# A change to a kernel

A Trainium2 kernel in raw Bass. Each change is traced through the code before it is run; then its result is given, and at the end why.

## The inputs

From the reference program:

~~~python
D_MODEL = 1024
BATCH = 1
SEQ = 128
DEPTH = 1
DEC_BATCH = 1
DEC_SEQ = 1024
PAST_LEN = 128
F32 = jnp.float32
GRID_W = 64
EPS = 1e-6
NEG = -1e30
M_HEADS = 4
M_WIDTH = D_MODEL // 2
M_DH = M_WIDTH // M_HEADS
M_CHUNK = 64
A_HEADS = 8
A_KV = 2
A_REP = A_HEADS // A_KV
A_DH = (D_MODEL // 2) // A_HEADS
WINDOW = 128
BLOCK = 128
ROPE_BASE = 10000.0
IN_SIZES = (M_WIDTH, M_WIDTH, M_WIDTH, M_WIDTH, 4 * M_HEADS, A_HEADS * A_DH, A_KV * A_DH, A_KV * A_DH)
IN_COLS = 4 * M_WIDTH + 4 * M_HEADS + (A_HEADS + 2 * A_KV) * A_DH
N_KEYS = 128
N_EXPERTS = N_KEYS * N_KEYS
P_HEADS = 8
P_DKEY = 256
P_HALF = P_DKEY // 2
P_TOPK = 16
P_TOKBLK = 128
kernel_name = 'hybrid_mlstm_swa_peer_diffusion_step'
_drawn_inputs = setup_inputs
def setup_inputs(seed: int = 0) -> dict:
    key = jax.random.key(seed)
    ks = jax.random.split(key, 28)
    def nrm(k, shape, s=1.0):
        return (s * jax.random.normal(k, shape)).astype(F32)
    gate_base = jnp.tile(jnp.repeat(jnp.array([0.0, 3.0], F32), M_HEADS), 2)
    return {
        'x_prompt': nrm(ks[0], (BATCH, SEQ, D_MODEL)),
        'x_sample': nrm(ks[1], (DEC_BATCH, DEC_SEQ, D_MODEL)),
        'c': nrm(ks[2], (DEC_BATCH, D_MODEL)),
        'cache_attn_k': nrm(ks[3], (DEC_BATCH, DEPTH, PAST_LEN, A_KV, A_DH)),
        'cache_attn_v': nrm(ks[4], (DEC_BATCH, DEPTH, PAST_LEN, A_KV, A_DH)),
        'state_mlstm_C': nrm(ks[5], (DEC_BATCH, DEPTH, 2, M_HEADS, M_DH, M_DH)),
        'state_mlstm_n': nrm(ks[6], (DEC_BATCH, DEPTH, 2, M_HEADS, M_DH)),
        'state_mlstm_m': nrm(ks[7], (DEC_BATCH, DEPTH, 2, M_HEADS)),
        'c_ctx': nrm(ks[8], (D_MODEL,)),
        'w_ada': nrm(ks[9], (DEPTH, D_MODEL, 6 * D_MODEL), D_MODEL ** -0.5),
        'b_ada': nrm(ks[10], (DEPTH, 6 * D_MODEL), 0.01),
        'norm1_g': 1.0 + nrm(ks[11], (DEPTH, D_MODEL), 0.05),
        'norm2_g': 1.0 + nrm(ks[12], (DEPTH, D_MODEL), 0.05),
        'w_in': nrm(ks[13], (DEPTH, D_MODEL, IN_COLS), D_MODEL ** -0.5),
        'b_gates': gate_base + nrm(ks[14], (DEPTH, 4 * M_HEADS), 0.5),
        'mh_norm_g': 1.0 + nrm(ks[15], (DEPTH, M_WIDTH), 0.05),
        'q_norm_g': 1.0 + nrm(ks[16], (DEPTH, A_DH), 0.05),
        'k_norm_g': 1.0 + nrm(ks[17], (DEPTH, A_DH), 0.05),
        'sink_logits': nrm(ks[18], (DEPTH, A_HEADS)),
        'w_out': nrm(ks[19], (DEPTH, D_MODEL, D_MODEL), D_MODEL ** -0.5),
        'peer_w_q': nrm(ks[20], (DEPTH, D_MODEL, P_HEADS * P_DKEY), D_MODEL ** -0.5),
        'peer_sub_a': nrm(ks[21], (DEPTH, N_KEYS, P_HALF), P_HALF ** -0.5),
        'peer_sub_b': nrm(ks[22], (DEPTH, N_KEYS, P_HALF), P_HALF ** -0.5),
        'peer_u': nrm(ks[23], (DEPTH, N_EXPERTS, D_MODEL), D_MODEL ** -0.5),
        'peer_v': nrm(ks[24], (DEPTH, N_EXPERTS, D_MODEL), P_HEADS ** -0.5),
    }
def setup_inputs(seed=0):
    import zlib
    import numpy as np
    out = dict(_drawn_inputs(seed))
    spreads = {}
    factors = {'state_mlstm_C': 5.638,
     'state_mlstm_n': 8.0,
     'state_mlstm_m': 8.0,
     'mh_norm_g': 3.198,
     'q_norm_g': 7.988,
     'sink_logits': 44.354}
    for name, (base, spread) in spreads.items():
        noise = np.random.default_rng([zlib.crc32(name.encode()), seed]).standard_normal(out[name].shape)
        drawn = base * np.exp(spread * noise) if base else spread * noise
        out[name] = __import__('jax').numpy.asarray(drawn.astype(out[name].dtype))
    for name, factor in factors.items():
        out[name] = (out[name] * factor).astype(out[name].dtype)
    return out
~~~

## The kernel

This version passes the check below. Parts that the changes do not touch are left out, as marked.

~~~python
from contextlib import ExitStack
from itertools import chain
import numpy as np
import concourse.bass as bass
from concourse import mybir
ALU = mybir.AluOpType
ACT = mybir.ActivationFunctionType
AX = mybir.AxisListType
F32 = mybir.dt.float32
U32 = mybir.dt.uint32
P = 128
D = 1024
KD = D // P
TILES = 9
COND = 2
MH, MW = 4, 512
AH, AKV, ADH = 8, 2, 64
QKH = AH + AKV
PH, TOPK = 8, 16
SLOTS = PH * TOPK
GROUP = 8
NSIDE = 2 * PH
# ... lines 23 to 27 left out
NEG = -1e30
C1 = P + 1
NC = 2
TOKS = P // NC
# ... lines 32 to 35 left out
    def __init__(self, eng, sem, per=0, t=0, tick=None):
        self.eng, self.sem, self.base, self.k, self.tick = eng, sem, t * per, 0, tick
    def link(self, ins):
        self.k += 1
        ins.then_inc(self.sem, 1)
        self.eng.wait_ge(self.sem, self.base + self.k)
        if self.tick is not None:
            self.eng.sem_inc(self.tick, 1)
def conditioning(nc, g, io):
    GROUPS = 3
    GC = ADA // GROUPS
    STRIPS = 4
    CH = GC // STRIPS
    RING = 4
    with ExitStack() as ctx:
        def sb(name, shape, dt=F32):
            return ctx.enter_context(nc.sbuf_tensor(name, shape, dt))
        def sem(name):
            return ctx.enter_context(nc.semaphore(name))
# ... lines 55 to 59 left out
        sel2 = sb("ada_sel2", [COND, COND, P])
# ... lines 61 to 64 left out
        acc = [ctx.enter_context(nc.psum_tensor(f"ada_acc{j}", [P, CH], F32)) for j in range(GROUPS)]
# ... lines 66 to 80 left out
        s_const = sem("ada_const_done")
        s_col = sem("ada_cols_done")
# ... lines 83 to 85 left out
        with nc.Block() as block:
            @block.sync
            def _(sp):
# ... lines 89 to 102 left out
                sp.wait_ge(s_gst, 32 * COND)
            @block.scalar
            def _(act):
# ... lines 106 to 108 left out
                act.activation(silu[:], cond[:], ACT.Exp, scale=-1.0).then_inc(s_exp, 1)
# ... lines 110 to 116 left out
                act.activation(g.rstd[:], g.rstd[:], ACT.Sqrt).then_inc(s_rt, 1)
            @block.gpsimd
            def _(pool):
# ... lines 120 to 135 stand in the diff
                pe.wait_ge(s_small, 48)
                for grp in range(GROUPS):
                    for k in range(KD):
                        c = grp * KD + k
                        pe.wait_ge(s_w[c % RING], 16 * (c // RING + 1))
                        for s in range(STRIPS):
                            mm = pe.matmul(acc[grp][32 * s:32 * s + COND, :], silu[:, k, :], wbuf[c % RING][:, s * CH:(s + 1) * CH],
                                           start=(k == 0), stop=False)
                        mm.then_inc(s_mm, 1)
                    if grp == 0:
                        pe.wait_ge(s_const, 1)
# ... lines 147 to 156 left out
                mm.then_inc(s_col, 1)
# ... lines 158 to 168 left out
            def _(dve):
# ... lines 170 to 174 left out
                dve.tensor_tensor(silu[:], silu[:], cond[:], ALU.mult).then_inc(s_silu, 1)
                dve.wait_ge(s_sq, TILES)
                dve.tensor_scalar(g.rstd[:], ss[:], 1.0 / D, EPS, ALU.mult, ALU.add).then_inc(s_ms, 1)
                dve.wait_ge(s_rt, 1)
                c.link(dve.reciprocal(g.rstd[:], g.rstd[:]))
                for grp in range(GROUPS):
                    dve.wait_ge(s_grp, grp + 1)
                    for s in range(STRIPS):
                        o = grp * GC + s * CH
                        dve.tensor_copy(mod[:, o:o + CH], acc[grp][32 * s:32 * s + COND, :]).then_inc(s_mod, 1)
                dve.wait_ge(s_col, 1)
# ... lines 186 to 199 left out
def gate_logs(act, g, t, s_in):
    act.wait_ge(s_in, t + 1)
    act.activation(g.soft[:], g.lf[:, bass.ds(t * P, P)], ACT.Abs).then_inc(g.s_soft, 1)
    act.wait_ge(g.s_soft, t * 3 + 1)
    act.activation(g.soft[:], g.soft[:], ACT.Exp, scale=-1.0).then_inc(g.s_soft, 1)
    act.wait_ge(g.s_soft, t * 3 + 2)
    act.activation(g.soft[:], g.soft[:], ACT.Ln, bias=1.0).then_inc(g.s_soft, 1)
def gate_rows(dve, g, t, c, both=None):
    cols = bass.ds(t * P, P)
# ... lines 209 to 220 left out
    end = bass.ds(t * P + P - 1, 1)
# ... lines 222 to 236 left out
def project_in(nc, g, io):
    with ExitStack() as ctx:
        def sb(name, shape, dt=F32):
            return ctx.enter_context(nc.sbuf_tensor(name, shape, dt))
        def sem(name):
            return ctx.enter_context(nc.semaphore(name))
        def psum(name):
            return ctx.enter_context(nc.psum_tensor(name, [P, 512], F32))
# ... lines 245 to 291 left out
        with nc.Block() as block:
# ... lines 293 to 398 left out
            def _(act):
                def scaled(t, par, cnd):
                    act.wait_ge(s_xT, t + 1)
                    for k in range(4, KD):
                        last = act.activation(hT[par][:, k, :], xTp[1][:, (k - 4) * P:(k - 3) * P], ACT.Identity,
# ... lines 404 to 449 left out
            def _(dve):
# ... lines 451 to 455 left out
                for d in range(2):
                    dve.memset(g.rows[d][:], 0.0).then_inc(s_pad, 1)
                for d in range(2):
                    last = dve.tensor_copy(g.sel[32 * d:32 * d + MH], g.ident[32 * d:32 * d + MH, 32 * d:32 * d + MH].unsqueeze(2)
                                           .to_broadcast([MH, MH, P]))
                last.then_inc(s_pad, 1)
                dve.wait_ge(s_pad, 7)
                def scaled(t, par, cnd):
                    dve.wait_ge(s_xT, t + 1)
                    for k in range(4):
                        last = dve.tensor_scalar(hT[par][:, k, :], xTp[0][:, k * P:(k + 1) * P], g.scale[:, 0, k, cnd:cnd + 1],
                                                 g.shift[:, 0, k, cnd:cnd + 1], ALU.mult, ALU.add)
                    last.then_inc(s_hT0, 1)
                def tile(t, par, first=False, seed=False, last=False):
# ... lines 470 to 483 left out
                    dve.tensor_scalar(rms[:], rms[:], 1.0 / ADH, EPS, ALU.mult, ALU.add).then_inc(s_rt_in, 1)
# ... lines 485 to 487 left out
                    dve.tensor_tensor(heads[:, 0:NK], heads[:, 0:NK], g10[:], ALU.mult).then_inc(s_normed, 1)
# ... lines 489 to 522 left out
                tile(TILES - 1, 0, last=True)
def mix_and_experts(nc, g, io):
    GROUP = 8
    DEPTH = GROUP // NC
    PAIRS = SLOTS // NC
    SUBS = 15
# ... lines 529 to 534 stand in the diff
    STEPS = TURN + 45
    WQ = 2
    STREAMED = 3
    HALF = NSIDE // 2 * P
    FILL = 8
    LOW = -3.0e38
    def tiles(t):
        return (t, 0 if t == 0 else TILES - t)
    START = (SUBS, 0, 17)
    DENSE = (36, 28, 0)
    def start(t):
# ... lines 546 to 551 stand in the diff
        if k < TURN + 22:
            return int(k % 3 == 0)
        return 1 + k % 2
# ... lines 555 to 585 left out
    with ExitStack() as ctx:
        def sb(name, shape, dt=F32, **kw):
            return ctx.enter_context(nc.sbuf_tensor(name, shape, dt, **kw))
        def sem(name):
            return ctx.enter_context(nc.semaphore(name))
        def psum(name, shape=(P, 512)):
            return ctx.enter_context(nc.psum_tensor(name, list(shape), F32))
        def ml(name, shape, dt=F32):
            return g.state.enter_context(nc.sbuf_tensor(name, shape, dt))
        rfix = [ml(f"ml_rfix{d}", [P, P]) for d in range(2)]
        qkT = [ml(f"ml_qkT{d}", [P, 2 * MH, P]) for d in range(2)]
        kk = [ml(f"ml_k{d}", [P, MH, P]) for d in range(2)]
        v1 = [ml(f"ml_v{d}", [P, MH, C1]) for d in range(2)]
        cols = [ml(f"ml_cols{d}", [P, 5, MH]) for d in range(2)]
        ew = [ml(f"ml_e{d}", [P, MH, P]) for d in range(2)]
        num = [ml(f"ml_num{d}", [P, MH, C1]) for d in range(2)]
# ... lines 602 to 607 stand in the diff
        gate2 = sb("fx_gate2", [P, D])
        h2r = [[sb(f"fx_h2_0_{i}", [P, D]) for i in range(NC)], h2r1]
        wsel = sb("fx_weighted_pick", [P, 2 * FILL, TOKS])
# ... lines 611 to 618 left out
        sc = sb("rt_scores", [P, NSIDE, P])
# ... lines 620 to 626 left out
        val = sb("rt_val", [P, NSIDE, TOPK])
        idx = sb("rt_idx", [P, NSIDE, TOPK], U32)
# ... lines 629 to 634 left out
        ab = sb("rt_ab", [P, 2, SLOTS])
        gsum = sb("rt_gsum", [P, PH])
        gex = sb("rt_gexp", [P, PH, TOPK])
# ... lines 638 to 644 stand in the diff
            ckT = esb("at_cache_kT", [P, P])
            cv = esb("at_cache_v", [P, AKV * ADH])
            sink = esb("at_sink", [P, AH])
            nsink = esb("at_sink_negated", [P, AH])
            mhg = esb("at_mh_g", [P, KD // 2])
            gate1 = esb("at_gate1", [P, D])
            s = [esb(f"at_s{i}", [P, 4 * P]) for i in range(2)]
            pT = [esb(f"at_pT{i}", [P, 4 * P]) for i in range(2)]
            nmx = esb("at_negmax", [P, AH])
            rs = esb("at_sum", [P, AH])
            es = esb("at_sink_exp", [P, AH])
            hq = esb("at_h_square", [P, MW])
# ... lines 657 to 663 left out
        w_q = sb("rt_w_q", [P, KD, 2 * D], side="right")
        acc = [psum(f"fx_acc{i}") for i in range(2)]
# ... lines 666 to 669 left out
        eP = acc[0][:].rearrange("p (h n) -> p h n", n=P)
        oE = acc[0][:].rearrange("p (h n) -> p h n", n=256)
        R = [x[:].rearrange("p (h n) -> p h n", n=256) for x in (acc[1], qP[0], qP[1])]
        misc = cP[:].rearrange("p h n -> p (h n)")
        qP0, cP0 = ST, aP[:].rearrange("p (h n) -> p h n", n=P)
        s_in = sem("ml_state_cleared")
        s_ld = [sem(f"ml_load{d}") for d in range(2)]
        s_r = sem("ml_rfix_ready")
        s_col = sem("ml_colT_done")
        s_cols = sem("ml_cols_ready")
# ... lines 680 to 685 stand in the diff
        s_t = sem("ml_inter_scaled")
        s_o = sem("ml_intra_done")
        s_n = sem("ml_num_ready")
# ... lines 689 to 696 left out
        s_const = sem("fx_const_ready")
# ... lines 698 to 732 left out
        s_hTe = sem("rt_h2T_ready")
        s_h2p = sem("rt_h2_turned")
        s_h2a = sem("fx_h2_rows_act")
# ... lines 736 to 742 stand in the diff
        s_qt = sem("rt_query_turned")
        s_qT = sem("rt_qT_ready")
        s_c = sem("rt_scores_done")
# ... lines 746 to 760 left out
        with nc.Block() as block:
            @block.sync
            def _(sp):
                def load_head(t):
# ... lines 765 to 767 left out
                    if t in (0, 1, 2, TILES - 1):
                        if t:
                            sp.wait_ge(s_nm, t * AH)
                        sp.dma_start(mask[:], io.att_mask[t]).then_inc(s_mk, 16)
# ... lines 772 to 780 left out
                def mixer(t):
                    for k in range(SUBS):
# ... lines 783 to 793 left out
                            if t == 0:
                                sp.dma_start(gate1[:], g.gate_dram[1]).then_inc(s_g1, 16)
# ... lines 796 to 806 stand in the diff
                            sp.wait_ge(s_route, t)
                            sp.wait_ge(s_x1o, t * 16 + 16)
# ... lines 809 to 815 stand in the diff
                    sp.wait_ge(s_x1o, t * 16 + 16)
                    sp.dma_start(h2r[t % 2][0][:], g.x1_dram[t]).then_inc(s_xi, 16)
                def store_y(t):
                    sp.wait_ge(s_out, t + 1)
                    sp.dma_start(io.y[t], h2r[t % 2][0][:]).then_inc(s_st, 16)
                def begin():
                    for d in range(2):
                        sp.wait_ge(s_hst[d], 16 * TILES)
                    sp.dma_start(gate2[:], g.gate_dram[COND]).then_inc(s_g2, 16)
                def load_cell(u):
                    t, d = divmod(u, 2)
                    ti = tiles(t)[d]
# ... lines 828 to 830 left out
                    sp.dma_start(qkT[d][:].rearrange("p h n -> p (h n)"), g.qkT_dram[ti]).then_inc(s_ld[d], 16)
                    sp.dma_start(kk[d][:].rearrange("p h n -> p (h n)"), g.kv_dram[ti, :, 0:MW]).then_inc(s_ld[d], 16)
                    sp.dma_start(v1[d][:, :, 0:P], g.kv_dram[ti, :, MW:2 * MW].rearrange("p (h n) -> p h n", h=MH)
                                 ).then_inc(s_ld[d], 16)
                def mlstm():
                    for u in range(UNITS + 1):
                        if 0 < u < UNITS - 1:
                            load_cell(u + 1)
                        if u in (1, 2):
                            d = u - 1
                            end = P - 1 if d == 0 else 0
                            sp.wait_ge(s_cn, 4 * u)
                            sp.dma_start(io.new_c[d], cs[d][:]).then_inc(s_so[d], 16)
                            sp.dma_start(io.new_m[d], g.mx[32 * d:32 * d + MH, end:end + 1]).then_inc(s_so[d], 16)
                            sp.wait_ge(s_so[d], 32)
                            sp.dma_start(cs[d][:], io.c0[d]).then_inc(s_so[d], 16)
# ... lines 847 to 849 left out
                def pair(t, r):
                    if t and r == 2:
                        load_x1(t - 1)
                    if t == 1 and r == 4:
                        sp.wait_ge(s_gated, 2)
                        sp.dma_start(gate2[:], g.gate_dram[COND + 1]).then_inc(s_g2, 16)
                    if t and r == 12:
                        store_y(t - 1)
                    if t == STREAMED - 1 and r == start(t):
                        sp.wait_ge(s_qd, NSIDE * STREAMED)
                        sp.wait_ge(s_x1o, TILES * 16)
                        for half in range(2):
                            part = slice(half * HALF, (half + 1) * HALF)
                            for k in range(KD):
                                sp.dma_start(w_q[:, k, part], io.w_q[k * P:(k + 1) * P, part]).then_inc(s_wqr[half], 16)
                load_cell(0)
                load_cell(1)
                for cg in range(AKV):
                    half = slice(cg * ADH, (cg + 1) * ADH)
# ... lines 869 to 874 left out
                load_head(0)
                sp.dma_start(x1[:], io.x[0]).then_inc(s_x, 16)
# ... lines 877 to 883 stand in the diff
                store_y(TILES - 1)
                sp.wait_ge(s_st, TILES * 16)
            @block.gpsimd
            def _(pool):
                c = Count(pool, s_pool)
                def mixer(t):
                    for k in range(SUBS):
                        if k == 4:
                            pool.wait_ge(s_hl, t * 32 + 32)
                            c.link(pool.tensor_tensor(hs, hs, hq[:], ALU.add))
                            pool.tensor_tensor(hq[:], hs, hs, ALU.mult).then_inc(s_hs, 1)
                        if k == 8:
# ... lines 896 to 899 left out
                            pool.tensor_tensor(hs, hs, sg[:], ALU.mult).then_inc(s_mixm, 1)
# ... lines 901 to 914 left out
                def turn_rows(u):
                    t, d = divmod(u, 2)
                    ti = tiles(t)[d]
                    if u >= 2:
                        pool.wait_ge(s_col, u - 1)
                    if u == UNITS - 2:
                        pool.wait_ge(g.s_rows, TILES)
                    if u == 3:
                        pool.wait_ge(g.s_rows, TILES + 1)
                    pool.tensor_copy(rfix[d][:], g.rows[d][:, ti * P:ti * P + P]).then_inc(s_r, 1)
                def divided(u):
# ... lines 926 to 929 left out
                    pool.tensor_tensor(hd[d][:].rearrange("p (h n) -> p h n", h=MH), num[d][:, :, 0:P],
                                       den[d][:].unsqueeze(2).to_broadcast([P, MH, P]), ALU.mult).then_inc(s_hd, 1)
                def mlstm():
                    for d in range(2):
                        pool.memset(v1[d][:, :, P:C1], 1.0)
                        last = pool.memset(cs[d][:], 0.0)
                    last.then_inc(s_in, 1)
                    turn_rows(0)
                    for u in range(UNITS + 1):
                        t, d = divmod(u, 2)
                        if u < UNITS:
                            pool.wait_ge(s_cols, u + 1)
                            pool.wait_ge(s_ld[d], t * 48 + 48)
# ... lines 943 to 948 stand in the diff
                            divided(u - 1)
                        yield
                        yield
                def begin():
                    pool.wait_ge(s_hd, UNITS)
# ... lines 954 to 962 left out
                pool.iota(iota[:], pattern=[[1, TOPK]], base=0, channel_multiplier=0,
                          allow_small_or_imprecise_dtypes=True).then_inc(s_const, 1)
                drive(begin, pair, mixer, route, mlstm)
            @block.tensor
            def _(pe):
                def mixer(t):
# ... lines 969 to 979 left out
                    def turn(h):
# ... lines 981 to 1032 left out
                def route(t):
                    qq = qP if t else qP0
                    cc = cP if t else cP0
# ... lines 1036 to 1043 stand in the diff
                        if k == 0 and half == 0:
                            pe.wait_ge(s_hTe, t * 2 + 2)
                        if k == 0 and half:
# ... lines 1047 to 1050 left out
                        mm.then_inc(s_qd, 1)
                    def turn(half):
                        pe.wait_ge(s_qs, t * 2 + half + 1)
                        for j in range(8):
                            mm = pe.transpose(qq[j // 4][:, (j % 4) * P:(j % 4 + 1) * P], qs[:, j * P:(j + 1) * P], g.ident[:])
# ... lines 1056 to 1071 left out
                    def rows(cg):
# ... lines 1073 to 1097 left out
                def mlstm():
                    pe.wait_ge(s_in, 1)
                    for u in range(UNITS + 1):
                        if u == UNITS:
# ... lines 1102 to 1105 left out
                        t, d = divmod(u, 2)
                        ti = tiles(t)[d]
                        end = P - 1 if d == 0 else 0
                        side = slice(32 * d, 32 * d + MH)
# ... lines 1110 to 1127 stand in the diff
                            pe.wait_ge(s_cn, u * 4)
                        if t == 1:
                            pe.wait_ge(s_so[d], 48)
                        for p in range(2):
                            for j in range(2):
                                h = 2 * p + j
                                mm = pe.matmul(R[p][:, j, 0:C1], qkT[d][:, h, :], cs[d][:, h, :], start=True, stop=True)
                            mm.then_inc(s_i, 1)
                        pe.wait_ge(s_e, u + 1)
                        for h in range(MH):
                            mm = pe.matmul(eP[:, h, :], qkT[d][:, MH + h, :], qkT[d][:, h, :], start=True, stop=True)
# ... lines 1139 to 1156 left out
                def begin():
                    pe.wait_ge(s_hd, UNITS)
# ... lines 1159 to 1169 left out
                pe.wait_ge(s_const, 2)
                drive(begin, pair, mixer, route, mlstm)
            @block.scalar
            def _(act):
                def mixer(t):
                    cnd = min(t, 1)
                    for k in range(SUBS):
# ... lines 1177 to 1184 left out
                        if k == 7:
                            act.wait_ge(s_dif, t + 1)
                            act.activation(es[:], es[:], ACT.Exp).then_inc(s_es, 1)
# ... lines 1188 to 1197 left out
                def route(t):
                    qq = qP if t else qP0
                    cc = cP[:] if t else cP0
                    for k in range(STEPS):
# ... lines 1202 to 1214 left out
                        if k == 4:
                            act.wait_ge(s_xT, t + 1)
                            cnd = min(t, 1)
                            for j in range(4, KD):
                                last = act.activation(hq2T[:, j, :], qq[1][:, (j - 4) * P:(j - 3) * P], ACT.Identity,
                                                      bias=g.shift[:, 1, j, cnd:cnd + 1], scale=g.scale[:, 1, j, cnd:cnd + 1])
                            last.then_inc(s_hTe, 1)
                        if ROWS < k <= ROWS + NC:
# ... lines 1223 to 1226 left out
                            act.activation(h2r[t % 2][cg][:, 512:D], qq[1][:], ACT.Copy).then_inc(s_h2a, 1)
                        half, j = divmod(k - TURN, 11)
                        if half in (0, 1) and j == 8:
                            act.wait_ge(s_qd, t * NSIDE + (half + 1) * KD)
                            for b in range(2):
                                last = act.activation(qs[:, b * 512:(b + 1) * 512], qq[b][:], ACT.Copy)
                            last.then_inc(s_qs, 1)
# ... lines 1234 to 1243 left out
                        if k == TURN + 40:
                            act.wait_ge(s_gd, t + 1)
                            act.activation(gex[:], gex[:], ACT.Exp).then_inc(s_ge, 1)
                        yield
                def store_h(u):
                    t, d = divmod(u, 2)
                    act.wait_ge(s_hd, u + 1)
                    act.dma_start(g.h_dram[d, tiles(t)[d]], hd[d][:]).then_inc(s_hst[d], 16)
                def mlstm():
                    for u in range(UNITS + 1):
                        if u == UNITS:
# ... lines 1255 to 1262 left out
                        act.wait_ge(s_col, u + 1)
                        if u >= 2:
# ... lines 1265 to 1272 stand in the diff
                            act.wait_ge(s_o, u * 2 - 2)
                        for h in range(MH):
                            last = act.activation(ew[d][:, h, :], eP[:, h, :], ACT.Exp, bias=cols[d][:, 0, h:h + 1])
                        last.then_inc(s_e, 1)
                        yield
                        for p in range(2):
                            act.wait_ge(s_i, u * 2 + (p + 1))
                            for j in range(2):
                                h = 2 * p + j
                                last = act.activation(num[d][:, h, :], R[p][:, j, 0:C1], ACT.Copy,
                                                      scale=cols[d][:, 1, h:h + 1])
                            last.then_inc(s_t, 1)
# ... lines 1285 to 1290 left out
                def pair(t, r):
# ... lines 1292 to 1297 left out
                    for i in range(sl.start, sl.stop):
                        last = act.activation(wsel[:, i, :], wsel[:, i, :], ACT.Copy, scale=gelu[:, i:i + 1])
                    last.then_inc(s_diag, 1)
                drive(begin, pair, mixer, route, mlstm)
            @block.vector
            def _(dve):
                ca = Count(dve, s_att)
                cr = Count(dve, s_mid)
                def mixer(t):
# ... lines 1307 to 1317 left out
                    for k in range(SUBS):
                        if 5 <= k < 5 + KD // 2 and t == 0:
                            j = k - 5
                            dve.wait_ge(s_wo, 16 * KD)
                            dve.tensor_scalar(w_out[:, j, :], w_out[:, j, :], mhg[:, j:j + 1], None, ALU.mult).then_inc(s_wom, 1)
# ... lines 1323 to 1329 left out
                        if k == 5:
                            dve.wait_ge(s_hs, t + 1)
                            ca.link(dve.tensor_reduce(hr[:], hq[:].rearrange("p (h n) -> p h n", h=MH), AX.X, ALU.add))
                            dve.tensor_scalar(hr[:], hr[:], 1.0 / P, EPS, ALU.mult, ALU.add).then_inc(s_hm, 1)
# ... lines 1334 to 1363 left out
                def top16(c, rows, src, left, v, ix):
                    lo, end = rows[0], rows[-1]
# ... lines 1366 to 1385 left out
                def route(t):
# ... lines 1387 to 1389 left out
                    for k in range(STEPS):
# ... lines 1391 to 1396 left out
                        if k == 4:
                            dve.wait_ge(s_xT, t + 1)
                            for j in range(4):
                                last = dve.tensor_scalar(hq2T[:, j, :], qq[0][:, j * P:(j + 1) * P], g.scale[:, 1, j, cnd:cnd + 1],
# ... lines 1401 to 1412 left out
                def choose(t):
# ... lines 1414 to 1438 left out
                    HH = PH // 2
                    h3 = flat.rearrange("p (q b) -> p q b", b=TOPK)
                    h4 = flat.rearrange("p (h a b) -> p h a b", h=HH, b=TOPK)
                    for side in range(2):
                        for half in range(2):
                            part = slice(half * HH * TOPK, (half + 1) * HH * TOPK)
# ... lines 1445 to 1460 left out
                    for cg in range(NC):
                        for half in range(NC):
                            to = gates[t % 2][half * TOKS:(half + 1) * TOKS, :].rearrange("p (h k c) -> p h k c", h=HS, c=NC)
                            part = slice(cg * TOKS, (cg + 1) * TOKS)
# ... lines 1465 to 1469 left out
                def mlstm():
                    cm = Count(dve, s_mlc)
                    for u in range(UNITS + 1):
                        if u:
                            finish(u - 1, cm)
                        if u == UNITS:
# ... lines 1476 to 1482 left out
                        if u == 2:
                            back_rows(cm)
# ... lines 1485 to 1495 stand in the diff
                    for p in range(2):
# ... lines 1497 to 1503 stand in the diff
                        nv = num[d][:, 2 * p:2 * p + 2, :]
                        dve.tensor_tensor(nv, nv, (R[0], oE)[p][:, :, 0:C1], ALU.add).then_inc(s_n, 1)
# ... lines 1506 to 1508 left out
                    cm.link(dve.scalar_tensor_tensor(den[d][:], num[d][:, :, P], -1.0, num[d][:, :, P], ALU.mult, ALU.max))
                    cm.link(dve.tensor_tensor(den[d][:], den[d][:], cols[d][:, 2, :], ALU.max))
                    dve.reciprocal(den[d][:], den[d][:]).then_inc(s_den, 1)
                lat = slice(P, TILES * P)
                back, new = slice(32, 64), slice(32, 32 + MH)
                def chunks(a):
                    return a.rearrange("h (c n) -> h c n", n=P)
                def back_max(cm):
                    cm.link(dve.tensor_tensor_scan(g.mx[back, lat][:, ::-1], g.lf[back, lat][:, ::-1], g.li[back, lat][:, ::-1],
                                                   g.mprev[back, TILES - 1:TILES], ALU.add, ALU.max))
                    dve.tensor_copy(g.mprev[back, 1:TILES - 1], chunks(g.mx[back, :])[:, 2:TILES, 0])
                    dve.tensor_scalar(g.rows[1][64:64 + MH, lat], g.mx[new, lat], -1.0, None, ALU.mult)
                def back_rows(cm):
                    cm.link(dve.tensor_tensor(g.cum[back, lat], g.cum[back, lat], g.mx[back, lat], ALU.subtract))
                    dve.tensor_tensor(chunks(g.rows[1][96:96 + MH, lat]), chunks(g.rows[1][0:MH, lat]),
# ... lines 1524 to 1530 stand in the diff
                def close(t):
                    dve.wait_ge(s_acc, (t + 1) * PAIRS)
                    dve.wait_ge(s_g2, 16 + 16 * min(t, 1))
                    for b in range(2):
                        hc = slice(b * 512, (b + 1) * 512)
                        dve.tensor_tensor(flat[:, hc], acc[b][:], gate2[:, hc], ALU.mult).then_inc(s_gated, 1)
                def add_x1(t):
                    dve.wait_ge(s_gated, t * 2 + 2)
                    dve.wait_ge(s_xi, t * 16 + 16)
                    xo = h2r[t % 2][0]
                    dve.tensor_tensor(xo[:], xo[:], flat, ALU.add).then_inc(s_out, 1)
                    dve.wait_ge(s_out, t + 1)
                def pair(t, r):
# ... lines 1544 to 1547 left out
                    if (r * NC) % FILL == 0:
# ... lines 1549 to 1551 left out
                        dve.tensor_tensor(wsel[:, lo:lo + FILL, :], pick[:].unsqueeze(1).to_broadcast([P, FILL, TOKS]),
                                          gates[t % 2][:, r * NC:r * NC + FILL].unsqueeze(2).to_broadcast([P, FILL, TOKS]),
                                          ALU.mult).then_inc(s_fill, 1)
# ... lines 1555 to 1566 left out
                dve.tensor_reduce(pick[:], g.ident[:].rearrange("p (s t) -> p t s", s=NC), AX.X, ALU.add).then_inc(s_const, 1)
                dve.wait_ge(s_const, 2)
                dve.wait_ge(s_small, 96)
                dve.tensor_scalar(nsink[:], sink[:], -1.0, None, ALU.mult).then_inc(s_const, 1)
                dve.wait_ge(s_const, 3)
# ... lines 1572 to 1574 left out
def program(nc, tensors):
    ctx = ExitStack()
    io = Names()
    io.x = tensors["x"]
    io.cond_cols = tensors["cond_cols"]
    io.w_ada = tensors["w_ada"]
    io.b_ada = tensors["b_ada"]
    io.norm_cols = tensors["norm_cols"]
    io.w_in = tensors["w_in"]
    io.b_gates = tensors["b_gates"]
    io.head_norm = tensors["head_norm"]
    io.trig = tensors["trig"]
    io.m0 = tensors["m0"]
    io.c0 = tensors["c0"]
    io.cache_kT = tensors["cache_kT"]
    io.cache_v = tensors["cache_v"]
    io.att_mask = tensors["att_mask"]
    io.sink = tensors["sink"]
    io.mh_g = tensors["mh_g"]
    io.w_out = tensors["w_out"]
    io.w_q = tensors["w_q"]
    io.subT = tensors["subT"]
    io.uv = tensors["uv"]
    io.y = tensors["y"]
    io.new_kv = tensors["new_kv"]
    io.new_c = tensors["new_c"]
    io.new_m = tensors["new_m"]
    with ctx:
        def sb(name, shape, dt=F32):
            return ctx.enter_context(nc.sbuf_tensor(name, shape, dt))
# ... lines 1605 to 1607 left out
        g.ident = sb("ident", [P, P])
# ... lines 1609 to 1616 left out
        g.s_rows = ctx.enter_context(nc.semaphore("gate_rows_ready"))
# ... lines 1618 to 1624 left out
        with ExitStack() as mixers:
            def msb(name, shape, dt=F32):
                return mixers.enter_context(nc.sbuf_tensor(name, shape, dt))
            g.akT = msb("att_kT", [P, (TILES + 2) * P])
            g.av = msb("att_v", [P, TILES + 2, AKV * ADH])
            with ExitStack() as state:
                def ssb(name, shape, dt=F32):
                    return state.enter_context(nc.sbuf_tensor(name, shape, dt))
# ... lines 1633 to 1640 stand in the diff
                g.back = ssb("gate_cum_back", [64, P])
                g.li = ssb("gate_in", [64, ROW])
                with ExitStack() as weights:
                    g.w_in = weights.enter_context(nc.sbuf_tensor("w_in", [P, KD, IN_COLS], F32, side="right"))
                    conditioning(nc, g, io)
                    g.new_kv = weights.enter_context(nc.sbuf_tensor("new_kv", [P, 2 * AKV * ADH], F32, side="right"))
                    g.lf = ssb("gate_forget", [64, ROW])
                    g.cum = ssb("gate_cum", [64, ROW])
                    g.mx = ssb("gate_max", [64, ROW])
                    g.inter = ssb("gate_inter", [64, ROW])
                    g.rows = [ssb(f"gate_rows{d}", [P, ROW]) for d in range(2)]
                    project_in(nc, g, io)
                mix_and_experts(nc, g, io)
def layout(inputs):
# ... lines 1655 to 1657 left out
    def cols(a):
# ... lines 1659 to 1673 left out
    mask = np.full((TILES, P, 4 * P), NEG, np.float32)
# ... lines 1675 to 1683 left out
    wq, wk, wv, wo, wg, waq, wak, wav = (w[:, a:b] for a, b in zip(edges[:-1], edges[1:]))
# ... lines 1685 to 1727 left out
    half = AKV * ADH
# ... lines 1729 to 1732 left out
~~~

## The check

Each version is built for the chip and then run in the instruction-level simulator with its race detector on. The run must end, and the outputs must be finite and agree with the reference within bounds. A version can fail by a data race, a semaphore race, a deadlock, NaN or inf, wrong values, a read of memory that it has not written, or a refusal by the build. The simulator fills memory that was never written with NaN and refuses most reads of bytes that still belong to an earlier tile. The race detector takes semaphore waits and drains, with what follows from them, as order. Queue order serves between TensorE's matmuls and transposes, except in the row-tile case below; on another engine it does not order a compute instruction's write after an earlier compute instruction's read, whatever the distance. It also counts as data races, when nothing orders them, two engines on one PSUM bank and 32-partition quadrant, reads included; two matmuls from different row tiles of one tiling mode into one bank and quadrant; and two Pool instructions in which different Q7 cores both read or both write the same 16 partitions, the cores being counted from each operand's start partition. A wait on an engine's compute instruction covers its earlier compute instructions. Most reads of SBUF or PSUM bytes last written under another tensor's name are refused, padding included.

## Change 1, to the kernel above

~~~diff
--- before.py
+++ after.py
@@ -120,16 +120,10 @@
                 c = Count(pool, s_pool)
                 c.link(pool.memset(g.ident[:], 0.0))
                 c.link(pool.memset(sel2[:], 0.0))
-                c.link(pool.memset(g.neg_after[:], 0.0))
-                c.link(pool.memset(g.neg_before[:], 0.0))
                 c.link(pool.affine_select(out=g.ident[:], in_=g.ident[:], compare_op=ALU.not_equal, fill=1.0,
                                           base=0, pattern=[[-1, P]], channel_multiplier=1))
-                c.link(pool.affine_select(out=sel2[:], in_=sel2[:], compare_op=ALU.not_equal, fill=1.0,
-                                          base=0, pattern=[[-1, COND], [0, P]], channel_multiplier=1))
-                c.link(pool.affine_select(out=g.neg_after[:], in_=g.neg_after[:], compare_op=ALU.is_ge, fill=NEG,
-                                          base=0, pattern=[[0, MH], [1, P]], channel_multiplier=-1))
-                pool.affine_select(out=g.neg_before[:], in_=g.neg_before[:], compare_op=ALU.is_ge, fill=NEG,
-                                   base=0, pattern=[[0, MH], [-1, P]], channel_multiplier=1).then_inc(s_const, 1)
+                pool.affine_select(out=sel2[:], in_=sel2[:], compare_op=ALU.not_equal, fill=1.0,
+                                   base=0, pattern=[[-1, COND], [0, P]], channel_multiplier=1).then_inc(s_const, 1)
             @block.tensor
             def _(pe):
                 pe.wait_ge(s_silu, 1)
@@ -529,6 +523,7 @@
     UNITS = 2 * TILES
     ML = 3 * UNITS
     LEAD = 6
+    FIRST = 3
     NG = NSIDE // 4
     TURN = 4
     ROWS = TURN + 24
@@ -546,6 +541,8 @@
         return START[t] if t < 3 else 0
     def due(t, r):
         return t < 2 and (t == 0 and r < SUBS or r >= DENSE[t] or r % 2) or t == 2
+    def ahead(m):
+        return 2 * WQ if m < NSIDE else WQ
     def cells_beside(k):
         if k < TURN:
             return 1
@@ -602,6 +599,8 @@
         den = [ml(f"ml_den{d}", [P, MH]) for d in range(2)]
         cs = [ml(f"ml_c{d}", [P, MH, C1]) for d in range(2)]
         hd = [ml(f"ml_h{d}", [P, MW]) for d in range(2)]
+        ends = ml("ml_tile_ends", [64, MH, TILES])
+        decay = ml("ml_tile_decay", [P, 2, MH, TILES])
         g.state.close()
         ring = [sb(f"fx_ring{i}", [P, 2 * D]) for i in range(GROUP)]
         h2r1 = [sb(f"fx_h2_1_{i}", [P, D]) for i in range(NC)]
@@ -638,7 +637,7 @@
         with ExitStack() as early:
             def esb(name, shape, dt=F32):
                 return early.enter_context(nc.sbuf_tensor(name, shape, dt, side="right"))
-            wq = [esb(f"rt_wq{i}", [P, HALF]) for i in range(WQ)]
+            wq = [esb(f"rt_wq{i}", [P, HALF]) for i in range(WQ)] + h2r[0]
             w_out = esb("at_w_out", [P, KD, D])
             aq = esb("at_qT", [P, AH // 2, P])
             mask = esb("at_mask", [P, 4 * P])
@@ -680,6 +679,7 @@
         s_gk = sem("ml_gk_ready")
         s_eP = sem("ml_eP_done")
         s_e = sem("ml_e_ready")
+        s_em = sem("ml_e_masked")
         s_qk = sem("ml_qk_done")
         s_sT = sem("ml_s_ready")
         s_i = sem("ml_inter_done")
@@ -736,7 +736,7 @@
         s_h2d = sem("fx_h2_rows_dve")
         s_x1o = sem("at_x1_stored")
         s_att = sem("at_dve_chain")
-        s_wq = [sem(f"rt_wq_in{i}") for i in range(WQ)]
+        s_wq = [sem(f"rt_wq_in{i}") for i in range(2 * WQ)]
         s_wqr = [sem(f"rt_w_q_in{i}") for i in range(2)]
         s_qd = sem("rt_query_done")
         s_qs = sem("rt_query_ready")
@@ -796,11 +796,12 @@
                         yield
                 def chunk(m):
                     if m < NSIDE * STREAMED:
-                        if m >= WQ:
-                            sp.wait_ge(s_qd, m - WQ + 1)
+                        if m >= ahead(m):
+                            sp.wait_ge(s_qd, max(m - ahead(m), NSIDE - 1 if m >= NSIDE else 0) + 1)
                         k, half = m % KD, m // KD % 2
-                        sp.dma_start(wq[m % WQ][:], io.w_q[k * P:(k + 1) * P, half * HALF:(half + 1) * HALF]
-                                     ).then_inc(s_wq[m % WQ], 16)
+                        i = m % ahead(m)
+                        sp.dma_start(wq[i][:], io.w_q[k * P:(k + 1) * P, half * HALF:(half + 1) * HALF]
+                                     ).then_inc(s_wq[i], 16)
                 def route(t):
                     for k in range(STEPS):
                         if k == 0 and t:
@@ -809,7 +810,11 @@
                             sp.dma_start(x1r, g.x1_dram[t]).then_inc(s_xr, 16)
                         half, j = divmod(k - TURN, 11)
                         if 0 <= half < 2 and j < KD:
-                            chunk(t * NSIDE + half * KD + j + WQ)
+                            m = t * NSIDE + half * KD + j
+                            if t or m + 2 * WQ < NSIDE:
+                                chunk(m + ahead(m))
+                            elif m + 2 * WQ - NSIDE < WQ:
+                                chunk(m + 2 * WQ)
                         yield
                 def load_x1(t):
                     sp.wait_ge(s_dot, (t + 1) * SLOTS)
@@ -877,7 +882,7 @@
                 sp.dma_start(gate1[:], g.gate_dram[0]).then_inc(s_g1, 16)
                 for k in range(KD):
                     sp.dma_start(w_out[:, k, :], io.w_out[k * P:(k + 1) * P, :]).then_inc(s_wo, 16)
-                for m in range(WQ):
+                for m in range(2 * WQ):
                     chunk(m)
                 drive(begin, pair, mixer, route, mlstm)
                 load_x1(TILES - 1)
@@ -943,6 +948,11 @@
                             pool.tensor_tensor(kk[d][:], kk[d][:], cols[d][:, 3, :].unsqueeze(2).to_broadcast([P, MH, P]),
                                                ALU.mult).then_inc(s_gk, 1)
                         yield
+                        if u < UNITS:
+                            pool.wait_ge(s_e, u + 1)
+                            turn = 1 if d == 0 else -1
+                            pool.affine_select(out=ew[d][:], in_=ew[d][:], compare_op=ALU.is_ge, fill=0.0, base=0,
+                                               pattern=[[0, MH], [turn, P]], channel_multiplier=-turn).then_inc(s_em, 1)
                         if u + 1 < UNITS:
                             turn_rows(u + 1)
                         if u:
@@ -1036,8 +1046,12 @@
                     def query(half, k):
                         m = t * NSIDE + half * KD + k
                         if t < STREAMED:
-                            pe.wait_ge(s_wq[m % WQ], 16 * (m // WQ + 1))
-                            w = wq[m % WQ][:]
+                            i = m % ahead(m)
+                            if m < NSIDE:
+                                pe.wait_ge(s_wq[i], 16 * (m // (2 * WQ) + 1))
+                            else:
+                                pe.wait_ge(s_wq[i], 16 * (NSIDE // (2 * WQ) + (m - NSIDE) // WQ + 1))
+                            w = wq[i][:]
                         else:
                             pe.wait_ge(s_wqr[half], 16 * KD)
                             w = w_q[:, k, half * HALF:(half + 1) * HALF]
@@ -1110,18 +1124,22 @@
                         pe.wait_ge(s_r, u + 1)
                         if u:
                             pe.wait_ge(s_cols, u)
-                        pe.transpose(misc[:, 0:P], rfix[d][:], g.ident[:])
-                        for h in range(MH):
-                            mm = pe.matmul(misc[:, P + h:P + h + 1], g.sel[side, h, :],
-                                           g.inter[side, ti * P + end:ti * P + end + 1], start=True, stop=True)
-                        mm.then_inc(s_col, 1)
+                        if u < FIRST:
+                            for h in range(MH):
+                                pe.matmul(misc[:, P + h:P + h + 1], g.sel[side, h, :],
+                                          g.inter[side, ti * P + end:ti * P + end + 1], start=True, stop=True)
+                        if u == FIRST:
+                            pe.wait_ge(g.s_rows, TILES + 1)
+                            for r in range(2):
+                                part = slice(32 * r, 32 * r + MH)
+                                pe.matmul(misc[:, 2 * P + r * MH * TILES:2 * P + (r + 1) * MH * TILES], g.ones[part, :],
+                                          ends[part].rearrange("p h t -> p (h t)"), start=True, stop=True)
+                        pe.transpose(misc[:, 0:P], rfix[d][:], g.ident[:]).then_inc(s_col, 1)
                         if u:
                             pe.wait_ge(s_n, u * 2)
                         for h in range(MH):
-                            pe.matmul(eP[:, h, :], g.sel[side, h, :], g.cum[side, ti * P:ti * P + P], start=(h == 0), stop=False)
-                        mask = g.neg_after if d == 0 else g.neg_before
-                        pe.matmul(acc[0][:], g.ident[:], mask[:].rearrange("p h n -> p (h n)"),
-                                  start=False, stop=True).then_inc(s_eP, 1)
+                            mm = pe.matmul(eP[:, h, :], g.sel[side, h, :], g.cum[side, ti * P:ti * P + P], start=True, stop=True)
+                        mm.then_inc(s_eP, 1)
                         yield
                         pe.wait_ge(s_ld[d], t * 48 + 48)
                         if u:
@@ -1265,8 +1283,13 @@
                             act.wait_ge(s_hd, u - 1)
                             act.wait_ge(s_gk, u - 1)
                         act.activation(cols[d][:, 0, :], misc[:, 0:MH], ACT.Copy)
-                        act.activation(cols[d][:, 1:4, :], misc[:, 32:P].rearrange("p (a r) -> p a r", a=3)[:, :, 0:MH], ACT.Exp)
-                        act.activation(cols[d][:, 4, :], misc[:, P:P + MH], ACT.Exp).then_inc(s_cols, 1)
+                        if u < FIRST:
+                            act.activation(cols[d][:, 4, :], misc[:, P:P + MH], ACT.Exp)
+                        last = act.activation(cols[d][:, 1:4, :], misc[:, 32:P].rearrange("p (a r) -> p a r", a=3)[:, :, 0:MH], ACT.Exp)
+                        if u == FIRST:
+                            last = act.activation(decay[:].rearrange("p r h t -> p (r h t)"),
+                                                  misc[:, 2 * P:2 * P + 2 * MH * TILES], ACT.Exp)
+                        last.then_inc(s_cols, 1)
                         act.wait_ge(s_cols, u + 1)
                         act.wait_ge(s_eP, u + 1)
                         if u >= 2:
@@ -1485,11 +1508,14 @@
                         yield
                         d = u % 2
                         dve.wait_ge(s_qk, u + 1)
-                        dve.wait_ge(s_e, u + 1)
+                        dve.wait_ge(s_em, u + 1)
                         dve.tensor_tensor(ew[d][:], eP, ew[d][:], ALU.mult).then_inc(s_sT, 1)
                         if u == 1:
                             gate_rows(dve, g, TILES - 1, cm)
                         yield
+                def kept(u, h):
+                    t, d = divmod(u, 2)
+                    return cols[d][:, 4, h:h + 1] if u < FIRST else decay[:, d, h, tiles(t)[d]:tiles(t)[d] + 1]
                 def finish(u, cm):
                     d = u % 2
                     dve.wait_ge(s_cols, u + 1)
@@ -1497,7 +1523,7 @@
                         dve.wait_ge(s_cd, u * 2 + (p + 1))
                         for j in range(2):
                             h = 2 * p + j
-                            dve.scalar_tensor_tensor(cs[d][:, h, :], cs[d][:, h, :], cols[d][:, 4, h:h + 1],
+                            dve.scalar_tensor_tensor(cs[d][:, h, :], cs[d][:, h, :], kept(u, h),
                                                      R[2 - p][:, j, 0:C1], ALU.mult, ALU.add).then_inc(s_cn, 1)
                         dve.wait_ge(s_t, u * 2 + (p + 1))
                         dve.wait_ge(s_o, u * 2 + (p + 1))
@@ -1524,7 +1550,13 @@
                                       chunks(g.cum[new, lat])[:, :, 0:1].to_broadcast([MH, TILES - 1, P]), ALU.add)
                     cm.link(dve.tensor_tensor(chunks(g.inter[back, lat]), chunks(g.cum[back, lat]),
                                               g.mprev[back, 1:TILES].unsqueeze(2).to_broadcast([32, TILES - 1, P]), ALU.add))
-                    dve.tensor_copy(g.rows[1][32:32 + MH, lat], g.inter[new, lat]).then_inc(g.s_rows, 1)
+                    dve.tensor_copy(g.rows[1][32:32 + MH, lat], g.inter[new, lat])
+                    for r in range(2):
+                        part = slice(32 * r, 32 * r + MH)
+                        end = P - 1 if r == 0 else 0
+                        last = dve.tensor_tensor(ends[part], chunks(g.inter[part, :])[:, :, end].unsqueeze(1).to_broadcast([MH, MH, TILES]),
+                                                 g.ident[part, part].unsqueeze(2).to_broadcast([MH, MH, TILES]), ALU.mult)
+                    last.then_inc(g.s_rows, 1)
                 def begin():
                     for d in range(2):
                         dve.wait_ge(s_hst[d], 16 * TILES)
@@ -1633,8 +1665,6 @@
                 ROW = TILES * P
                 g.state = state
                 g.sel = ssb("sel", [64, MH, P])
-                g.neg_after = ssb("neg_after", [P, MH, P])
-                g.neg_before = ssb("neg_before", [P, MH, P])
                 g.ones = ssb("gate_ones", [64, P])
                 g.mprev = ssb("gate_max_before", [64, TILES + 1])
                 g.soft = ssb("gate_softplus", [64, P])
~~~

### Trace

**Step 1. Hunks in order.**
- conditioning, pool: memsets and selects of `neg_after` and `neg_before` go; `s_const` moves to the `sel2` select.
- Constants: `FIRST = 3`, `ahead(m)`.
- State: `ends` [64,4,9] and `decay` [128,2,4,9] are added to the `ml` stack.
- `wq` becomes four buffers, the last two being `h2r[0]`; `s_wq` has four semaphores; `s_em` is new.
- sp: `chunk`, its calls in `route`, and the prologue change.
- pool mlstm: an `affine_select` on `ew[d]` after `s_e`, incrementing `s_em`.
- PE `query`: slot and wait value.
- PE mlstm: per-unit decay columns only for u < 3; at u == 3 two matmuls into `misc[:, 256:328]`; transpose moves last; the mask matmul into `acc[0]` goes.
- act: `cols[...,4]` only for u < 3, `decay` at u == 3.
- dve: waits `s_em`; `kept`; `back_rows` builds `ends`.
- program: the two mask tensors go.

**Step 2. Conditioning.** Is `ident` still covered by `s_const`? Its select is linked through `c.link` before the final `sel2` select, which increments `s_const`. Apart from the one around the `sel2` select, the removed links only touched the removed masks. Closed on the printed lines.

**Step 3. Overlay space.** `ring`, `h2r1`, `gate2` are laid from the start of the closed state: 65536 + 8192 + 4096 = 77824, so `h2r[0]` begins at 77824. State now: `sel` 2048, `ones` 512, `mprev` 40, `soft` 512, `back` 512, `li` 4608, `lf`/`cum`/`mx`/`inter` 18432, `rows` 9216 = 35880. The `ml` tensors: 1024 + 8192 + 4096 + 4128 + 160 + 4096 + 4128 + 32 + 4128 + 4096 = 34080, plus 144 + 288. The total is 70392, below 77824, so early DMAs into `h2r[0]` miss the live cell state. `cs` slides from about 65832 to 61736, under `ring[7]`; pool `begin` waits `s_hd` UNITS, and `finish(17)` updates `cs` before its `s_den`. `decay` has its last read in the same `finish(17)`, earlier on dve than that `s_den`.

**Step 4. Weight ring, shapes and counts.** HALF = 8 × 128 = 1024 = D, so `h2r[0]` fits. Prologue: m = 0..3 into slots 0..3 without a wait. Route 0: m = 0 issues chunk 4, wait `s_qd` ≥ 1; m = 11 issues chunk 15, wait ≥ 12; m = 12 issues chunk 16, wait max(14,15)+1 = 16; m = 13 issues chunk 17, wait 16; m = 14, 15 issue none. Route 1: m = 16 issues chunk 18, wait 17; route 2: m = 45 issues chunk 47; later ones are refused by `m < NSIDE * STREAMED`.
PE waits: slot 0 for m = 12 is 64; m = 16 is 16 × (4 + 0 + 1) = 80; m = 18 is 96. Increments in slot 0 come from m = 0, 4, 8, 12, 16, 18, which agrees. No slot has two DMAs in flight.

**Step 5. Does sp block too early?** At m = 12, k = 19, sp waits for `s_qd` 16, which PE reaches at k = 22. `cells_beside` gives one cell in that span, k = 21. `load_cell(u + 1)` is issued at the start of unit u and its data is awaited in the second cell of unit u+1, four cells later. PE therefore does not need the load sp is holding back. `drive` is left out; on the printed spacing there is no cycle.

**Step 6. `h2r[0]` reused as rows.** Writes of rows by act come for k > ROWS = 28, after PE's last query at k = 22. The exact waits at the row copies are left out, but their operands come from PE transposes, and a wait on a later PE instruction covers the earlier queries.

**Step 7. Masking.** For d = 0 the predicate is t − s ≥ 0, for d = 1 s − t ≥ 0, the same as the deleted masks. The select follows `s_e` u+1, and the multiply waits `s_em` u+1. `ew[d]` is rewritten by act after `s_o`, downstream of that multiply. Could the unmasked exponential overflow? It is F_t − F_s + i_s − m_t over at most 128 steps; with forget bias near 3, each step's log is around −0.1 to −0.3, giving some tens, under 88. A select then replaces the entry rather than multiplying it. All operands are SBUF, legal for pool.

**Step 8. `ends`.** `inter` is linked before its reads. `g.inter[part]` and `g.ident[part, part]` start in the same quadrant. The last op increments `g.s_rows`; PE at u = 3 waits TILES + 1. That increment sits in dve's u == 2 body, and pool's `turn_rows(3)` waits for the same value, so no new cycle. Tensor `ends` is written on partitions 0..3 and 32..35, exactly what PE reads.

**Step 9. PE at u == FIRST.** The loop issues:
`pe.matmul(misc[:, 2 * P + r * MH * TILES:...], g.ones[part, :], ends[part]...)` for r = 0, 1.
With r = 0, `part` is 0..3, so K = 4 from partition 0: row tile 0. With r = 1, `part` is 32..35: the row tile at 32. Output columns are 256..291 and 292..327, all in the one bank of `cP`; M = 128 covers all four quadrants. Does queue order serve? The Trainium skill's PSUM page says that different row tiles may not access the same bank at the same time, that software must synchronise them, and that disjoint addresses do not help: row-tile writes to one bank × quadrant raise the collision or give wrong sums. The `pe.wait_ge(g.s_rows, TILES + 1)` stands before the loop. Nothing stands between r = 0 and r = 1.

**Step 10. Is anything of this kind protected elsewhere?** The older matmuls in one unit all use `side`, a single row tile. Unit u uses the other side from u−1, but into `misc` they are parted by `pe.wait_ge(s_cols, u)`, and into `eP` by `pe.wait_ge(s_n, u * 2)`. Both waits follow completion of the earlier side's matmuls. The new pair has no such wait. The full-height transpose after it has K = 128, a different mode, and supplies no order between the pair.

**Step 11. act side.** `decay` is read from the bank after `s_col` u+1, on the transpose, and dve reads it after `s_cols` 4. `kept(3, h)` indexes `decay[:, 1, h, 8]`, tiles(1)[1] = 8. Values agree with the old per-unit exponential.

**Step 12. Weighing.** Ring arithmetic, masking and the overlay hold. The fault is the unsynchronised pair of matmuls from row tiles 0 and 32 into the `cP` bank at u = 3, present on every schedule because no semaphore can order them. The forecast is a reported data race in PSUM.

Verdict before the run: it fails with a data race (chance of passing: 8 in 100).

### Result

The version failed with a data race.

~~~text
PsumBankConflict: PSUM bank conflict (core 0): PE WRITE(rt_cP) and the earlier PE WRITE(rt_cP) both use PSUM bank 7, partitions 0-31, and nothing orders them: the earlier instruction is PE instruction #918 and engine PE is only synchronized with PE instructions through #905. PSUM collision: two Tensor Engine matmuls from different row tiles (stationary operands at SBUF partitions 0 and 32, tiling mode 32x128) write the same PSUM bank quadrant (partitions 0-127 and 0-127) without ordering. The PE array runs different row tiles of one tiling mode concurrently; on trn2 this is NRT error 1004 (PSUM_COLLISION) at 4 or more fp32 columns per matmul and silently wrong sums at 1-2 columns.
Prior Instruction I-6698 :  PE Matmult wait:S[gate_rows_ready]>=10 out=[dt.float32@rt_cP_set+256:[[512, 128], [1, 36]]] in=[dt.float32@ml_tile_ends_set:[[36, 4], [1, 36]], dt.float32@gate_ones_set:[[128, 4], [1, 128]]] start_tensor_calc=True stop_tensor_calc=True tile_size=(32, 128) tile_position=(0, 0) 
Current Instruction I-6699 :  PE Matmult out=[dt.float32@rt_cP_set+292:[[512, 128], [1, 36]]] in=[dt.float32@ml_tile_ends_set+1152:[[36, 4], [1, 36]], dt.float32@gate_ones_set+4096:[[128, 4], [1, 128]]] start_tensor_calc=True stop_tensor_calc=True tile_size=(32, 128) tile_position=(32, 0) 
~~~

## Trying a fix

Step 9 found this fault. I-6698 is the r = 0 matmul, tile_position (0, 0), into rt_cP columns 256 to 291; I-6699 is r = 1, tile_position (32, 0), from column 292. Both are in bank 7, and PE is synchronized only through #905, so r = 1 needs a wait on r = 0.

~~~diff
--- before.py
+++ after.py
@@ -681,4 +681,5 @@
         s_e = sem("ml_e_ready")
         s_em = sem("ml_e_masked")
+        s_fwd = sem("ml_decay_forward_done")
         s_qk = sem("ml_qk_done")
         s_sT = sem("ml_s_ready")
@@ -1133,6 +1134,9 @@
                             for r in range(2):
                                 part = slice(32 * r, 32 * r + MH)
-                                pe.matmul(misc[:, 2 * P + r * MH * TILES:2 * P + (r + 1) * MH * TILES], g.ones[part, :],
-                                          ends[part].rearrange("p h t -> p (h t)"), start=True, stop=True)
+                                mm = pe.matmul(misc[:, 2 * P + r * MH * TILES:2 * P + (r + 1) * MH * TILES], g.ones[part, :],
+                                               ends[part].rearrange("p h t -> p (h t)"), start=True, stop=True)
+                                if r == 0:
+                                    mm.then_inc(s_fwd, 1)
+                                    pe.wait_ge(s_fwd, 1)
                         pe.transpose(misc[:, 0:P], rfix[d][:], g.ident[:]).then_inc(s_col, 1)
                         if u:
~~~

The r = 0 matmul raises s_fwd on completion, and PE waits for 1 before issuing r = 1, so the two row tiles are ordered. The branch runs once, at u == 3, so the count is exact, and the wait depends only on an instruction already issued. One more semaphore takes no SBUF. The remaining risk is a second fault in the weight ring, the overlay or the left-out writers of g.inter and g.ones. Chance of passing: 83 in 100.

The patched version stopped with an error in the simulator.

~~~text
RuntimeError: Attempt to update semaphore #128 fx_stored but uncleared and last updated by ada_gates_stored
~~~

### A second try, on top of the first

The run ended without a PSUM report, but the first patch fell short in its means. The message says that fx_stored updates semaphore #128 while it still holds what ada_gates_stored left there. conditioning's semaphores leave scope before mix_and_experts makes its own, so a number can be handed out again. Change 1 added s_em and two of s_wq, and the first patch added s_fwd. Likely, as the allocator and the declaration of fx_stored are not printed, the unused numbers ran out there. The repair can order the two row tiles without s_fwd. Unit 3 needs only side 1 and unit 4 only side 0, so one matmul in each is parted by `pe.wait_ge(s_cols, u)`, which follows the transpose of unit 3. As a margin, s_in, otherwise raised only once in the printed lines, can also count the masks, which frees s_em.

~~~diff
--- before.py
+++ after.py
@@ -680,6 +680,4 @@
         s_eP = sem("ml_eP_done")
         s_e = sem("ml_e_ready")
-        s_em = sem("ml_e_masked")
-        s_fwd = sem("ml_decay_forward_done")
         s_qk = sem("ml_qk_done")
         s_sT = sem("ml_s_ready")
@@ -954,5 +952,5 @@
                             turn = 1 if d == 0 else -1
                             pool.affine_select(out=ew[d][:], in_=ew[d][:], compare_op=ALU.is_ge, fill=0.0, base=0,
-                                               pattern=[[0, MH], [turn, P]], channel_multiplier=-turn).then_inc(s_em, 1)
+                                               pattern=[[0, MH], [turn, P]], channel_multiplier=-turn).then_inc(s_in, 1)
                         if u + 1 < UNITS:
                             turn_rows(u + 1)
@@ -1130,13 +1128,8 @@
                                 pe.matmul(misc[:, P + h:P + h + 1], g.sel[side, h, :],
                                           g.inter[side, ti * P + end:ti * P + end + 1], start=True, stop=True)
-                        if u == FIRST:
+                        if u in (FIRST, FIRST + 1):
                             pe.wait_ge(g.s_rows, TILES + 1)
-                            for r in range(2):
-                                part = slice(32 * r, 32 * r + MH)
-                                mm = pe.matmul(misc[:, 2 * P + r * MH * TILES:2 * P + (r + 1) * MH * TILES], g.ones[part, :],
-                                               ends[part].rearrange("p h t -> p (h t)"), start=True, stop=True)
-                                if r == 0:
-                                    mm.then_inc(s_fwd, 1)
-                                    pe.wait_ge(s_fwd, 1)
+                            pe.matmul(misc[:, 2 * P:2 * P + MH * TILES], g.ones[side, :],
+                                      ends[side].rearrange("p h t -> p (h t)"), start=True, stop=True)
                         pe.transpose(misc[:, 0:P], rfix[d][:], g.ident[:]).then_inc(s_col, 1)
                         if u:
@@ -1291,7 +1284,7 @@
                             act.activation(cols[d][:, 4, :], misc[:, P:P + MH], ACT.Exp)
                         last = act.activation(cols[d][:, 1:4, :], misc[:, 32:P].rearrange("p (a r) -> p a r", a=3)[:, :, 0:MH], ACT.Exp)
-                        if u == FIRST:
-                            last = act.activation(decay[:].rearrange("p r h t -> p (r h t)"),
-                                                  misc[:, 2 * P:2 * P + 2 * MH * TILES], ACT.Exp)
+                        if u in (FIRST, FIRST + 1):
+                            last = act.activation(decay[:, d, :, :].rearrange("p h t -> p (h t)"),
+                                                  misc[:, 2 * P:2 * P + MH * TILES], ACT.Exp)
                         last.then_inc(s_cols, 1)
                         act.wait_ge(s_cols, u + 1)
@@ -1513,5 +1506,5 @@
                         d = u % 2
                         dve.wait_ge(s_qk, u + 1)
-                        dve.wait_ge(s_em, u + 1)
+                        dve.wait_ge(s_in, u + 2)
                         dve.tensor_tensor(ew[d][:], eP, ew[d][:], ALU.mult).then_inc(s_sT, 1)
                         if u == 1:
~~~

Side 1 is ready for kept(3, h) after s_cols 4 and side 0 for kept(4, h) after s_cols 5, and each unit touches misc from one row tile before its full-height transpose. s_in reaches u + 2 with the mask of unit u; those increments follow PE's wait for 1 through s_e. Two semaphores fewer than in the failed try should keep fx_stored off #128. The risk is that the left-out allocation order differs from this reading. Chance of passing: 80 in 100.

The patched version passed the check.

The run confirms that both faults are gone in the simulator; the patched version was not run on a chip. The patch cures: each side's matmul has its own unit, parted by `pe.wait_ge(s_cols, u)`. It gives up only having both sides' matmuls and their single exponential in unit 3. That the semaphore numbers ran out is a guess at left-out lines.

## Why change 1 failed

The deciding rule is in the Trainium skill's PSUM page: row tiles of one tiling mode may not write one bank and quadrant unordered, and queue order does not serve. Before the change each unit wrote `misc` from one side, and the wait on `s_cols` parted the units.

The first try's run adds a second rule: a semaphore number last updated under another name may not be updated again while it is uncleared.

A chip would be harmed by the first fault too: 36 fp32 columns exceed the 4 at which error 1004 is raised.

The trace in hindsight. Step 9 decided it, and it holds.

Step 3 is not exact in "under `ring[7]`": by its own sums `cs` takes 4128 bytes from 61736 and ends at 65864, while the ring ends at 65536, so its last 328 bytes lie under the first `h2r1` buffer.

Step 10 is false in "The older matmuls in one unit all use `side`": the `qkT` matmuls of the same unit contract over 128 partitions. Only the `g.sel` matmuls use `side`.

Step 12 is false in "no semaphore can order them": none does in the failing version, while in the patched version `s_cols` orders the two sides in units 3 and 4.

Step 5 missed a waiter in "four cells later": that holds for PE, but pool waits `s_ld` in the first cell of unit u+1, three cells later, still more than the one cell in that span.

Step 5 rested on the left-out `drive` and PE step schedule, step 6 on left-out row-copy waits, and step 7 guessed the gate range. The patched version keeps the weight ring, the row reuse and the select, so its simulator pass settles those doubts for this check, not for a chip.

The trace did not ask whether new semaphores reuse numbers from an earlier phase. The first try met that with one more semaphore.

To carry over. When several small matmuls of one tiling mode are batched into one PSUM bank, compare the start partitions of their stationary operands: in the 32-row mode, starts at 0 and 32 are different row tiles. Where their outputs share a bank and a 32-partition quadrant, they need a wait or an explicit drain between them even with disjoint columns; otherwise place them in separate banks or quadrants, or give both one row tile. Before adding a semaphore for that wait, see whether an existing one already parts the places.
